# A change to a kernel

A Trainium2 kernel in Tile for eight cores. Each change is traced through the code before it is run; then its result is given, and at the end why.

## The inputs

From the reference program:

~~~python
D_MODEL = 1024
BATCH = 1
SEQ = 512
DEPTH = 1
CTX_LEN = 256
GRID_W = 64
NORM_EPS = 1e-6
A_GROUPS = 8
A_WIDTH = 1024
A_GW = A_WIDTH // A_GROUPS
A_CHUNK = 128
B_HEADS = 8
B_HEAD_DIM = 128
B_WIDTH = B_HEADS * B_HEAD_DIM
B_CHUNK = 64
SHORT_CONV = 3
D_FF = 2816
FFN_CONV = 3
OFF_K = 0
OFF_V = OFF_K + B_WIDTH
OFF_BA = OFF_V + B_WIDTH
OFF_Q = OFF_BA + 4 * B_HEADS
OFF_Z = OFF_Q + B_WIDTH
OFF_U = OFF_Z + B_WIDTH
OFF_AV = OFF_U + A_WIDTH
OFF_GA = OFF_AV + A_WIDTH
OFF_GB = OFF_GA + D_MODEL
IN_COLS = OFF_GB + D_MODEL
STATE_COLS = OFF_Q
kernel_name = 'hybrid_gmlp_gdn_dit_block'
_first_inputs = setup_float32
_narrow_inputs = setup_float32
~~~

The reference program's inputs, by name, type and shape, before any split over the cores:

~~~text
x: bfloat16 [1, 512, 1024]
c: bfloat16 [1, 1024]
ctx: bfloat16 [1, 256, 1024]
c_ctx: bfloat16 [1024]
w_mod: bfloat16 [1, 1024, 6144]
b_mod: bfloat16 [1, 6144]
norm1_g: bfloat16 [1, 1024]
w_in: bfloat16 [1, 1024, 8224]
conv_qkv: bfloat16 [1, 3, 3072]
a_log: bfloat16 [1, 2, 8]
dt_bias: bfloat16 [1, 2, 8]
onorm_g: bfloat16 [1, 128]
w_proj_b: bfloat16 [1, 1024, 1024]
a_ln_g: bfloat16 [1, 1024]
a_ln_b: bfloat16 [1, 1024]
a_ws: bfloat16 [1, 8, 128, 128]
a_bs: bfloat16 [1, 8, 128]
w_proj_a: bfloat16 [1, 1024, 1024]
w_out: bfloat16 [1, 1024, 1024]
norm2_g: bfloat16 [1, 1024]
w_up: bfloat16 [1, 1024, 5632]
ffn_conv_w: bfloat16 [1, 3, 2816]
ffn_conv_b: bfloat16 [1, 2816]
w_down: bfloat16 [1, 2816, 1024]
final_g: bfloat16 [1024]
~~~

## The kernel

This version passes the check below. Parts that the changes do not touch are left out, as marked.

~~~python
import numpy as np
import ml_dtypes
from concourse import mybir
import concourse.bass as bass
BF = mybir.dt.bfloat16
F32 = mybir.dt.float32
I32 = mybir.dt.int32
I16 = mybir.dt.int16
ALU = mybir.AluOpType
AF = mybir.ActivationFunctionType
G8 = [list(range(8))]
EPS = 1e-6
D = 1024
NB = 1056 + 1024
OFF_K, OFF_V, OFF_BA, OFF_Q = 0, 1024, 2048, 2080
OFF_Z, OFF_U, OFF_AV, OFF_GA = 3104, 4128, 5152, 6176
A8 = ("core_a", "core_b", "hbm")
LEVELS = [1, 2, 4, 8, 16, 32, 64]
def input_shard_spec():
    return {
        "x": (None, A8, None),
        "ctx": (None, A8, None),
# ... lines 23 to 32 left out
def _const_table():
# ... lines 34 to 38 left out
    def add(name, m):
        nonlocal pos
        cols[name] = (pos, pos + m.shape[1])
        pos += m.shape[1]
        mats.append(m.astype(np.float32))
    add("id", p == f)
    add("ones", np.ones((128, 128)))
    add("tf", p <= f)
    add("tb", p >= f)
# ... lines 48 to 51 left out
    for s in LEVELS:
        lo = np.array([b * 2 * s + t for b in range(64 // s) for t in range(s)])
        hi = lo + s
        i = np.arange(128)[:, None]
        add(f"mf{s}", np.where((i // (2 * s) == lo[None] // (2 * s)) & (i % (2 * s) >= s), 1.0, 0.0))
        add(f"mb{s}", np.where((i // (2 * s) == hi[None] // (2 * s)) & (i % (2 * s) < s), 1.0, 0.0))
    return np.concatenate(mats, 1).astype(ml_dtypes.bfloat16), cols
def kernel(tc, ins, outs):
    nc = tc.nc
    V, S, T, P = nc.vector, nc.scalar, nc.tensor, nc.gpsimd
# ... lines 62 to 69 left out
    def bank(name, shape, dt=F32, tag="b"):
        return ps.tile(shape, dt, name=name, tag=tag, bufs={"b": 5, "f": 2, "a": 1}[tag])
    cur = [eb]
    def tile(name, shape, dt=BF, pool=None, tag=None):
        return (pool or cur[0]).tile(shape, dt, name=name, **({"tag": tag, "bufs": 1} if tag else {}))
# ... lines 75 to 77 left out
    def C(name):
        a, b = ccol[name]
        return cst[:, a:b]
# ... lines 81 to 88 left out
    def rows(eng, t, r0, ap, n=128):
        k = ap.shape[-1] // n
        eng.dma_start(out=t[r0 : r0 + k, 0:n], in_=ap.rearrange("o (k p) -> (o k) p", p=n))
    xin = tile("xin", [96, D])
    wm1 = tile("wm1", [128, 8, 256], tag="wm1")
    nc.sync.dma_start(out=xin[0:64, :], in_=ins["x"][0])
    rows(nc.scalar, prm, 0, ins["c"])
    rows(nc.scalar, prm, 8, ins["c_ctx"].rearrange("(o d) -> o d", o=1))
    nc.scalar.dma_start(out=cst[:, 0:256], in_=ctab[:, 0:256])
    nc.sync.dma_start(out=xin[64:96, :], in_=ins["ctx"][0])
    nc.sync.dma_start(out=wm1[:], in_=w_mod[:, bass.ds(pid * 256, 256)].rearrange("(k p) f -> p k f", p=128))
    rows(nc.scalar, prn, 0, ins["norm1_g"])
    S.activation(one1[:], one1[:], AF.Tanh)
# ... lines 102 to 109 left out
    def wslice(name, off, n=128):
        t = tile(name, [128, 8, n], tag=name)
        d = nc.sync.dma_start(out=t[:], in_=w_in[:, bass.ds(pid * n + off, n)].rearrange("(k p) f -> p k f", p=128))
        return t, d
    wk, _ = wslice("wk", OFF_K)
    later = []
    wba = tile("wba", [128, 8, 32])
    later.append(nc.sync.dma_start(out=wba[:], in_=w_in[:, OFF_BA : OFF_BA + 32].rearrange("(k p) f -> p k f", p=128)))
    wq, d = wslice("wq", OFF_Q)
    later.append(d)
# ... lines 120 to 126 left out
    for j in range(2):
        later.append(nc.sync.dma_start(out=wg[:, :, 128 * j : 128 * j + 128], in_=w_in[:, bass.ds(pid * 128 + (OFF_GA + 1024 * j), 128)].rearrange("(k p) f -> p k f", p=128)))
    wz, d = wslice("wz", OFF_Z)
    later.append(d)
    def ld(eng, out_, in_):
        later.append(eng.dma_start(out=out_, in_=in_))
    aw = tile("aw", [128, 128])
    ld(nc.sync, aw[:], ins["a_ws"][0, 0])
    absr = tile("absr", [1, 128])
    ld(nc.sync, absr[:], ins["a_bs"][0])
    ld(nc.sync, prb[20:21, :], ins["a_ln_g"][:, :])
    lnb = tile("lnb", [128, 128])
    ld(nc.sync, lnb[:], ins["a_ln_b"].broadcast_to([128, 128]))
    ong = tile("ong", [128, 128])
    ld(nc.sync, ong[:], ins["onorm_g"].broadcast_to([128, 128]))
    wm2 = tile("wm2", [128, 8, 512])
    ld(nc.sync, wm2[:], w_mod[:, bass.ds(pid * 512 + 2048, 512)].rearrange("(k p) f -> p k f", p=128))
    ffp = tile("ffp", [4, 384])
    V.memset(ffp[:], 0.0)
    ld(nc.sync, ffp[0:3, 0:352], ins["ffn_conv_w"][0])
    ld(nc.sync, ffp[3:4, 0:352], ins["ffn_conv_b"][:, :])
    r8 = lambda ap: ap.rearrange("o (k p) -> (o k) p", p=128)
    ld(nc.sync, prb[0:8, :], r8(ins["norm2_g"]))
    ld(nc.sync, prb[8:16, :], r8(ins["final_g"].rearrange("(o d) -> o d", o=1)))
    ld(nc.sync, prb[16:20, :], r8(b_mod[:, bass.ds(pid * 512 + 2048, 512)]))
    def big(name, src, k, n, pool=None):
        t = tile(name, [128, k, n], pool=pool)
        for h in range(0, k, 2):
            later.append(nc.sync.dma_start(out=t[:, h : h + 2, :], in_=src[h * 128 : (h + 2) * 128, :].rearrange("(k p) f -> p k f", p=128)))
        return t
    wpa = big("wpa", ins["w_proj_a"][0], 8, 1024, sb)
# ... lines 158 to 163 left out
    lsg = tile("lsg", [128, 8, 8], F32, pool=sb)
    gag = [tile(f"gag{j}", [128, 8, 64], pool=sb) for j in range(2)]
    usg = tile("usg", [128, 8, 64], pool=sb)
    og = tile("og", [128, 8, 64], pool=sb)
    allout = [xg, cg, m1g, m2g, lsg, *gag, usg, og]
    ccx = [None, None]
    def open_cc(stack, tiles):
        ccx[0] = stack.enter_context(tc.collective(replica_groups=G8, shared_outs=[t[:] for t in tiles], sems=len(tiles)))
        ccx[1] = iter(ccx[0].sems)
    es2 = ExitStack()
    open_cc(es2, allout)
    def gather(dst, src, pat="R p f -> S p R f", rearr=False):
        cc = ccx[0]
        sem = next(ccx[1])
        inc = cc.remote_dma_broadcast_einops(dst, src, remote_sem=sem, **{"rearrange" if rearr else "repeat": pat})
        cc.wait_inc(sem, inc, acquire=[dst])
    def order(i_, j_, cls=mybir.DependencyClass.NoSync):
        tc.add_manual_dep(i_.ins, j_.ins.name, mybir.DependencyInfo(cls, mybir.DependencyReason.DATA), reason="order")
        return i_
    def nosync(i_, j_):
        return order(i_, j_)
    def sync(i_, j_):
        return order(i_, j_, mybir.DependencyClass.Sync)
    def warm(n, after):
        p = bank("warm", [128, 512], F32, "f")
        for _ in range(n):
            after = nosync(T.matmul(p[:], C("id"), cst[:, 0:512], start=True, stop=True), after)
        return after
    def rsqrt(x, shape, name):
        y = tile(name + "_y", shape, F32)
        t = tile(name + "_t", shape, F32)
        V.tensor_scalar(t[:].bitcast(I32), x.bitcast(I32), 1, None, ALU.logical_shift_right)
        V.tensor_scalar(y[:].bitcast(I32), t[:].bitcast(I32), -1, 0x5F3759DF, ALU.mult, ALU.add)
        for _ in range(2):
            V.scalar_tensor_tensor(t[:], x, -0.5, y[:], ALU.mult, ALU.mult)
            V.tensor_tensor(t[:], t[:], y[:], ALU.mult)
            V.scalar_tensor_tensor(y[:], t[:], 1.5, y[:], ALU.add, ALU.mult)
        return y
    pws = {}
    for nm_, e_ in (("m", -0.5), ("p", 0.5)):
        t_ = tile("pw" + nm_, [128, 1], F32, pool=sb)
        V.memset(t_[:], e_)
        pws[e_] = t_
    def power(x, shape, name, e, op0=None, s0=0.0):
        y = tile(name, shape, F32)
        if op0 is not None:
            P.tensor_scalar(y[:], x, s0, None, op0)
            x = y[:]
        return y, P.tensor_tensor(y[:], x, pws[e][0 : shape[0], 0:1].broadcast_to(shape), ALU.pow)
    sqj = tile("sqj", [96, D], tag="sqj")
    ssa = tile("ssa", [96, 2], F32)
    sq_i = S.activation(sqj[:, 0:512], xin[:, 0:512], AF.Square, accum_out=ssa[:, 0:1])
    V.tensor_tensor_reduce(sqj[:, 512:1024], xin[:, 512:1024], xin[:, 512:1024], 1.0, D * EPS, ALU.mult, ALU.add, ssa[:, 1:2])
    Yt = [[tile(f"Y{d}{l}", [128, 6, 128], pool=sb, tag=f"Y{d}{l}") for l in range(6)] for d in range(2)]
    yz = [(l, d) for l in range(6) for d in range(2)]
# ... lines 219 to 225 left out
    th = tile("cth", [128, 16], F32)
    nosync(S.activation(th[:], pT[:, 0:16], AF.Tanh, scale=0.5), sq_i)
    V.scalar_tensor_tensor(th[:], th[:], 1.0, pT[:, 0:16], ALU.add, ALU.mult)
    cT = tile("cT", [128, 8, 2], pool=sb)
    cT_i = V.tensor_scalar(cT[:].rearrange("p k v -> p v k"), th[:].rearrange("p (v k) -> p v k", v=2), 0.5, None, ALU.mult)
    ssx = tile("ssx", [96, 1], F32)
    ssx_i = nosync(V.tensor_scalar(ssx[:], ssa[:, 0:1], ssa[:, 1:2], 1.0 / D, ALU.add, ALU.mult), cT_i)
    rsx, rsx_i = power(ssx[:], [96, 1], "rsx", -0.5)
    nosync(rsx_i, zero_i)
    xn = tile("xn", [96, D], tag="xn")
    xn_i = V.tensor_scalar(xn[:, 0:512], xin[:, 0:512], rsx[:], None, ALU.mult)
    xn2_i = S.activation(xn[:, 512:1024], xin[:, 512:1024], AF.Copy, scale=rsx[:])
    m1p = bank("m1p", [128, 2, 2])
    for j in range(2):
        for k in range(8):
            m1_i = T.matmul(m1p[:, j, :], wm1[:, k, j * 128 : (j + 1) * 128], cT[:, k, :], start=k == 0, stop=k == 7)
    pnp = bank("pnp", [128, 10], BF)
    nosync(T.transpose(pnp[:], prn[:, :], cst[0:10, 0:10]), m1_i)
    pN = tile("pN", [128, 10], F32)
    nosync(V.tensor_copy(pN[:], pnp[:]), xn_i)
    n1T, b1T = pN[:, 0:8], pN[:, 8:10]
    m1s = tile("m1s", [128, 2, 2], F32)
    V.tensor_tensor(m1s[:], m1p[:], b1T.unsqueeze(2).broadcast_to([128, 2, 2]), ALU.add)
    fl = lambda t: t[:].rearrange("p a b -> p (a b)")
    fl3 = lambda t: t[:].rearrange("p r a b -> p r (a b)")
    gather(m1g[:], fl(m1s))
    cxp = bank("cxp", [128, 8, 32], BF)
    for k in range(8):
# ... lines 254 to 266 left out
    V.tensor_tensor(cts[:], ctf[:], bc(m1v[:, 0:8, 1:2], 32), ALU.add)
    gather(fl3(cg), fl(cts))
    gate = None
    for k in range(8):
        if k % 2:
            ins_ = V.tensor_scalar(xts[:, k, :], xtp[k % 2][:, k // 2, :], A1[:, k, 0:1], m1v[:, k, 0:1], ALU.mult, ALU.add)
        else:
            ins_ = S.activation(xts[:, k, :], xtp[k % 2][:, k // 2, :], AF.Identity, scale=A1[:, k, 0:1], bias=m1v[:, k, 0:1])
        pgate = ins_
    gather(fl3(xg), fl(xts))
    def pg(i_):
        tc.add_manual_dep(i_.ins, pgate.ins.name, mybir.DependencyInfo(mybir.DependencyClass.Sync, mybir.DependencyReason.DATA), reason="keep the queue free")
        return i_
    def tok_mm(outf, h, nt, w, after=None):
        for t in range(nt):
            for k in range(8):
                i_ = T.matmul(outf(t), h[:, k, 128 * t : 128 * t + 128], w[:, k, :], start=k == 0, stop=k == 7)
                if after is not None:
                    order(i_, after)
        return i_
    pe = [None]
    def pe_order(i_):
        if pe[0] is not None:
            order(i_, pe[0])
        pe[0] = i_
        return i_
    def mm(o, l, r, start, stop):
        return pe_order(T.matmul(o, l, r, start=start, stop=stop))
    def tr(o, i_):
        return pe_order(T.transpose(o, i_, C("id")))
    fills = []
    def fill(n):
        for _ in range(min(n, len(fills))):
            fills.pop(0)()
    hx = tile("hx", [128, 8, 512])
    hc = tile("hc", [128, 8, 256])
    for k in range(8):
        hc_i = P.tensor_copy(hc[:, k, :].rearrange("p (r f) -> p r f", r=8), cg[:, :, k, :])
        hg_i = hc_i if k == 0 else hg_i
    for d in later:
        sync(d, hg_i)
    wbs = tile("wbs", [128, 8, 4])
    wbs_i = pg(P.tensor_copy(wbs[:].unsqueeze(3), wba[:].rearrange("p k (c h) -> p k c h", h=8)[:, :, :, bass.ds(pid, 1)]))
    nosync(wbs_i, hc_i)
    for l, d in yz[4:]:
        nosync(zero(l, d), wbs_i)
    for k in range(8):
        hx_i = V.tensor_copy(hx[:, k, :].rearrange("p (r f) -> p r f", r=8), xg[:, :, k, :])
# ... lines 315 to 317 left out
    def proj_c(w, h, n, tag):
        st = {}
        def go(k):
            if k == 0:
                st["p"] = bank("pj", [128, n], F32, tag)
            mm(st["p"][:].rearrange("p (r f) -> p r f", r=8), w[:, k, :], h[:, :, k, :], k == 0, k == 7)
            if k == 7:
                st["r"] = eb.tile([128, n], BF, name="cvr", tag=f"cvr{n}", bufs=2)
                st["i"] = S.activation(st["r"][:], st["p"][:], AF.Copy)
        return st, [lambda k=k: go(k) for k in range(8)]
    def conv_c(st, wi, n, dst, tag, after=None):
        s2 = {}
        def go(k):
# ... lines 331 to 338 left out
            else:
                mm(y[:, 0 : n - 1], dg[:, 3 * wi + 2, :], r[:, 1:n], False, True)
                u = eb.tile([128, n], BF, name="cvu", tag=f"cvu{n}", bufs=2)
                t_ = s2["t"] = S.activation(u[:], y[:], AF.Tanh, scale=0.5)
                if after is not None:
                    nosync(t_, after[0])
                s2["v"] = V.scalar_tensor_tensor(dst, u[:], 1.0, y[:], ALU.add, ALU.mult)
        return s2, [lambda k=k: go(k) for k in range(3)]
    def run(ts):
        for t_ in ts:
            t_()
    def toks(src, n, nm, tag, evac):
        st = {}
        def go(t):
            if t == 0:
                st["tp"] = bank("tp" + nm, [128, n, 128], BF, tag)
            tr(st["tp"][:, t, :], src[:, t * 128 : (t + 1) * 128])
            if t == n - 1:
                evac(st["tp"])
        return [lambda t=t: go(t) for t in range(n)]
    def proj_tm(w, tag, st):
        def go(t, k):
            if t == 0 and k == 0:
                st["p"] = bank("pt", [128, 4, 128], F32, tag)
            st["i"] = mm(st["p"][:, t, :], hx[:, k, 128 * t : 128 * t + 128], w[:, k, :], k == 0, k == 7)
        return [lambda t=t, k=k: go(t, k) for t in range(4) for k in range(8)]
    def proj_cm(w, j0, tag, done):
        st = {}
        def go(b, k):
            if b == 0 and k == 0:
                st["p"] = bank("pu", [128, 512], F32, tag)
            mm(st["p"][:, 256 * b : 256 * b + 256].rearrange("p (r f) -> p r f", r=4), w[:, k, j0 : j0 + 128], xg[:, 4 * b : 4 * b + 4, k, :], k == 0, k == 7)
            if b == 1 and k == 7:
                done(st["p"])
        return [lambda b=b, k=k: go(b, k) for b in range(2) for k in range(8)]
# ... lines 374 to 383 left out
    for i in range(9):
        i_ = V.tensor_scalar(dg[:, i, :], C("id"), cvT[:, i // 3, i % 3 : i % 3 + 1], None, ALU.mult)
        if i > 2:
            order(i_, hx_i)
# ... lines 388 to 397 left out
    for t in range(6):
        for k in range(8):
            src = hc[:, k, 128 * t : 128 * t + 128] if t < 2 else hx[:, k, 128 * t - 256 : 128 * t - 128]
            mm(bap[:, t, :], src, wbs[:, k, :], k == 0, k == 7)
    za = tile("za", [128, 6, 2], F32)
# ... lines 403 to 405 left out
    tb = tile("tb", [128, 6, 2], F32)
    tb_i = S.activation(tb[:], bap[:, :, 0:2], AF.Tanh, scale=0.5)
    ze_i = S.activation(zab[:], zab[:], AF.Exp)
    kcv, t_ = conv_c(st_kx, 0, 512, kT[:, 256:768], "b")
    run(t_)
    nosync(kcv["t"], ze_i)
    order(kcv["v"], zab_i)
    eal = tile("eal", [128, 2], F32)
    nosync(S.activation(eal[:], alog[:], AF.Exp), pgate)
    zln = tile("zln", [128, 6, 2], F32)
    ln_i = nosync(S.activation(zln[:], zab[:], AF.Ln, bias=1.0), kcv["t"])
    nosync(ln_i, tb_i)
    lexp_i = nosync(S.activation(one1[:], one1[:], AF.Exp), ln_i)
    sq = tile("rksq", [128, 6, 128], tag="rksq")
    order(V.tensor_tensor(sq[:].rearrange("p t f -> p (t f)"), kT[:], kT[:], ALU.mult), zab_i)
# ... lines 421 to 426 left out
    for t in range(6):
        mm(ssp[:, t : t + 1], sq[:, t, :], C("ones")[:, 0:1], True, True)
    kss = tile("rkss", [128, 6], F32)
    V.tensor_scalar(kss[:], ssp[:], 4 * EPS, None, ALU.add)
    rk2 = tile("rk2", [128, 6], F32)
    V.reciprocal(rk2[:], kss[:])
# ... lines 433 to 435 left out
    for t0, n in ((0, 4), (4, 2)):
        b_ = bank("kk", [128, n, 128])
        for t in range(n):
            c = slice((t0 + t) * 128, (t0 + t + 1) * 128)
            mm(b_[:, t, :], kT[:, c], kT[:, c], True, True)
        kk.append(b_)
# ... lines 442 to 450 left out
    for i_ in (ka_i, kb_i):
        nosync(i_, g_i)
    st_vc, t_vc = proj_c(wv, cg, 256, "f")
    st_vx, t_vx = proj_c(wv, xg, 512, "f")
    run(t_vc)
    gt = tile("gt", [128, 2, 6, 128], tag="gt")
    E = tile("E", [128, 2, 6, 128])
    gf = g[:].rearrange("p d t -> p (d t)")
    for d in range(2):
        for t in range(6):
            i_ = (P if d == 1 and t > 2 else V).tensor_scalar(gt[:, d, t, :], C("tb" if d else "tf"), g[:, d, t : t + 1], None, ALU.mult)
            if d == 0:
                gtd_i = i_
            if not (d == 1 and t > 2):
                gtv_i = i_
            else:
                gtp_i = i_
    gh = tile("gh", [128, 12])
    gl = tile("gl", [128, 12])
    nosync(P.tensor_copy(gh[:], gf), gtp_i)
    gl_i = P.tensor_tensor(gl[:], gf, gh[:], ALU.subtract)
    qk4 = tile("qk4", [128, 6], F32)
    nosync(P.tensor_scalar(qk4[:], kss[:], 0.25, None, ALU.mult), gl_i)
    irk, _ = power(qk4[:], [128, 6], "irk", 0.5)
    for d in range(2):
        e0 = bank("e0", [128, 2, 128])
        st = C("sb" if d else "sf")
        mm(e0[:], st, gt[:, d, 0:2, :], True, True)
        S.activation(E[:, d, 0:2, :], e0[:], AF.Exp)
        e1 = bank("e1", [128, 4, 128])
        mm(e1[:], C("id"), C("nb" if d else "nf").unsqueeze(1).broadcast_to([128, 4, 128]), True, False)
        mm(e1[:], st, gt[:, d, 2:6, :], False, True)
        e_i = S.activation(E[:, d, 2:6, :], e1[:], AF.Exp)
        if d == 0:
            run(t_av[16:24])
    for t in (4, 5):
        nosync(S.activation(kkj[:, 1, t, :], kk[1][:, t - 4, :], AF.Copy, scale=njs[:, 1, t : t + 1]), e_i)
    for i_ in (ka_i, kb_i):
        nosync(i_, gtv_i)
    order(V.tensor_tensor(kkj[:, 1, 0:4, :], kk[0][:], kj(1, 0, 4), ALU.mult), gtv_i)
    cup = bank("cup", [128, 36])
    for o, m_, a, n in ((0, "tf", 0, 6), (6, "tb", 6, 6), (12, "sf", 0, 6), (18, "sb", 6, 6), (24, "ones", 0, 12)):
        mm(cup[:, o : o + n], C(m_), gh[:, a : a + n], True, False)
        mm(cup[:, o : o + n], C(m_), gl[:, a : a + n], False, True)
    ex = tile("ex", [128, 3, 2, 6], F32)
    ex_i = S.activation(ex[:].rearrange("p a d t -> p (a d t)"), cup[:], AF.Exp)
    nosync(ex_i, e_i)
    MT = tile("MT", [128, 2, 6, 128])
    for d in range(2):
# ... lines 500 to 509 left out
    for t in range(4):
        g_i = S.activation(va[:, t, :], av["p"][:, t, :], AF.Gelu_apprx_tanh, accum_out=lst[:, 0, t : t + 1])
        nosync(g_i, ex_i)
    gelu_i = [g_i]
    Ti = [tile(f"Ti{d}", [128, 6, 128]) for d in range(2)]
    Ri = [tile(f"Ri{d}", [128, 6, 128]) for d in range(2)]
    idb = C("id").unsqueeze(1).broadcast_to([128, 6, 128])
    for d in range(2):
        nosync(P.tensor_copy(Ti[d][:], idb), hc_i)
        nosync(P.tensor_copy(Ri[d][:], idb), hc_i)
    def half(ap, hi, s):
        v = ap.rearrange("p m (b h s) -> p m b h s", h=2, s=s)
        return v[:, :, :, 1 if hi else 0, :]
    def wide(ap, s):
        return ap.rearrange("p (b s) -> p b s", s=s).unsqueeze(1).broadcast_to([128, 6, 64 // s, s])
    chains = {}
    def chained(key, i_):
        if key in chains:
            order(i_, chains[key])
        chains[key] = i_
        return i_
    def first_level(d):
        tcol = half(Ti[d][:], d == 1, 1)
        yp = bank("yp", [128, 6, 64, 1])
        for m in range(6):
            mm(yp[:, m], MT[:, d, m, :], tcol[:, m], True, True)
        chained("v", V.copy_predicated(tcol, wide(C(f"{'mb' if d else 'mf'}1").bitcast(I16), 1), yp[:]))
    def first_r(d):
        rcol, msk = half(Ri[d][:], d == 0, 1), C(f"{'mf' if d else 'mb'}1")
        if d:
            return chained("v", V.copy_predicated(rcol, wide(msk.bitcast(I16), 1), half(MT[:, d], d == 0, 1)))
        r1 = tile(f"r1{d}", [128, 6, 64, 1])
        P.tensor_tensor(r1[:], half(MT[:, d], d == 0, 1), wide(msk, 1), ALU.mult)
        return P.tensor_tensor(rcol, rcol, r1[:], ALU.add)
    Ys = {}
    def step_y(d, s):
        Y = Yt[d][LEVELS.index(s) - 1]
        tcol = half(Ti[d][:], d == 1, s)
        yp = bank("yp", [128, 6, 64 // s, s])
        for m in range(6):
            mm(yp[:, m], MT[:, d, m, :], tcol[:, m], True, True)
        chained("v", V.tensor_tensor(half(Y[:], d == 1, s), yp[:], wide(C(f"{'mb' if d else 'mf'}{s}"), s), ALU.mult))
        Ys[d] = Y
    pend = {}
    def pre_z(d, s):
        if s < 64:
            tcol = half(Ti[d][:], d == 1, s)
            zp = pend["z", d] = bank("zp", [128, 6, 64 // s, s])
            if d:
                mm(zp[:], C("id"), tcol, True, False)
    def step_z(d, s):
        if s == 64:
            return
        tcol, yc = half(Ti[d][:], d == 1, s), half(Ys[d][:], d == 1, s)
        zp = pend["z", d]
        for m in range(6):
            mm(zp[:, m], Ri[d][:, m, :], yc[:, m], d == 0, d == 0 or m == 5)
        if d:
            chained("s", S.copy(tcol, zp[:]))
        else:
            chained("v", V.tensor_tensor(tcol, tcol, zp[:], ALU.add))
    def step_w(d, s):
        rcol = half(Ri[d][:], d == 0, s)
        wp = bank("wp", [128, 6, 64 // s, s])
        if d:
            mm(wp[:], C("id"), rcol, True, False)
        for m in range(6):
            mm(wp[:, m], Ys[d][:, m, :], rcol[:, m], d == 0, d == 0 or m == 5)
        if d:
            chained("s", S.copy(rcol, wp[:]))
        else:
            chained("v", V.tensor_tensor(rcol, rcol, wp[:], ALU.add))
    ktok = tile("ktok", [128, 6, 128])
# ... lines 583 to 587 left out
    QK = tile("QK", [128, 2, 4, 128], tag="xn")
# ... lines 589 to 592 left out
    def ev_k(tp):
        S.copy(ktok[:], tp[:])
        for d in range(2):
            nosync(P.tensor_tensor(nkg[:, d], ktok[:], col(nex[:, d], 6), ALU.mult), r0_i)
        for d in range(2):
            P.tensor_tensor(kd[:, d], ktok[:], col(jx[:, d], 6), ALU.mult)
    def ev_v(tp):
        for t in range(6):
            S.activation(vs[:, t, :], tp[:, t, :], AF.Copy, scale=irk[:, t : t + 1])
    def ev_q(tp):
        S.copy(qtok[:], tp[:])
        for d in range(2):
            P.tensor_tensor(qg[:, d], qtok[:], col(ex[:, 0, d, 2:6], 4), ALU.mult)
    qn = {}
    def q_norm(t):
        if t == 0:
            sq = tile("rqsq", [128, 4, 128])
            V.tensor_tensor(sq[:].rearrange("p t f -> p (t f)"), qT[:], qT[:], ALU.mult)
            qn["sq"], qn["p"] = sq, bank("rqssp", [128, 4], F32, "f")
        mm(qn["p"][:, t : t + 1], qn["sq"][:, t, :], C("ones")[:, 0:1], True, True)
        if t == 3:
            V.tensor_scalar(qss[:], qn["p"][:], 4 * EPS, None, ALU.add)
            V.tensor_scalar(rq2[:], qss[:], 16384.0 * EPS, None, ALU.mult)
    def qk_mm(t):
        if t == 0:
            qn["k"] = bank("qk", [128, 4, 128], F32, "f")
        mm(qn["k"][:, t, :], kT[:, (t + 2) * 128 : (t + 3) * 128], qT[:, t * 128 : (t + 1) * 128], True, True)
    def qk_done(d, h):
        for t in (2 * h, 2 * h + 1):
            S.activation(QKj[:, d, t, :], qn["k"][:, t, :], AF.Copy, scale=js[:, d, t + 2 : t + 3])
        if h:
            P.tensor_tensor(QK[:, d], QKj[:, d], E[:, d, 2:6, :], ALU.mult)
# ... lines 625 to 629 left out
    def mix_a():
        p = bank("awp", [128, 128], BF, "f")
        tr(p[:], aw[:])
        S.copy(awT[:], p[:])
    def mix_b():
        p = bank("scp", [128, 128], F32, "f")
        mm(p[:], lnb[:], awT[:], True, False)
        mm(p[:], C("ones")[0:1, :], absr[:], False, True)
        S.copy(sc[:], p[:])
    def late_a():
        p = bank("prbp", [128, 34], BF, "f")
        pe_order(T.transpose(p[:, 0:21], prb[:], cst[0:21, 0:21]))
        for j in range(3):
            pe_order(T.transpose(p[:, 22 + 4 * j : 26 + 4 * j], ffp[:, j * 128 : (j + 1) * 128], cst[0:4, 0:4]))
        S.copy(pB[:, 0:21], p[:, 0:21])
        S.copy(pB[:, 22:34], p[:, 22:34])
# ... lines 646 to 649 left out
    def z_done():
        p = zs_["p"]
        S.activation(zt[:], p[:], AF.Tanh, scale=0.5)
        V.scalar_tensor_tensor(zz[:].rearrange("p t f -> p (t f)"), zt[:].rearrange("p t f -> p (t f)"), 1.0, p[:].rearrange("p t f -> p (t f)"), ALU.add, ALU.mult)
        P.tensor_tensor(zz[:], zz[:], ong[:].unsqueeze(1).broadcast_to([128, 4, 128]), ALU.mult)
    def zf(n):
        return [t_z.pop(0) for _ in range(n)]
# ... lines 657 to 682 left out
    for n_, s in enumerate(LEVELS[1:]):
# ... lines 684 to 699 left out
        if n_ == 0:
            vsq = tile("vsq", [128, 128])
            for t in range(4):
                S.activation(vsq[:], va[:, t, :], AF.Square, accum_out=lst[:, 1, t : t + 1])
            gather(lsg[:], fl(lst))
    uT = tile("uT", [128, 512])
    gs = tile("gs", [128, 2, 512], tag="wk")
    t_u = proj_cm(wu, 0, "f", lambda p: S.activation(uT[:], p[:], AF.Gelu_apprx_tanh))
    def g_done(p, j):
        S.activation(gs[:, j, :], p[:], AF.Tanh, scale=0.5)
        gather(gag[j][:], gs[:, j, :], "R p (S f) -> S p R f", True)
    t_g = [t_ for j in range(2) for t_ in proj_cm(wg, j * 128, "f", lambda p, j=j: g_done(p, j))]
    A2 = tile("A2", [128, 8], F32, pool=sb)
# ... lines 713 to 715 left out
    def late_m(j):
        if j == 0:
            lt["m"] = bank("m2p", [128, 4], F32, "a")
        for k in range(8):
            mm(lt["m"][:, j : j + 1], wm2[:, k, j * 128 : (j + 1) * 128], cT[:, k, 0:1], k == 0, k == 7)
    def late_done():
        m2s = tile("m2s", [128, 4], F32)
        V.tensor_tensor(m2s[:], lt["m"][:], pB[:, 16:20], ALU.add)
        gather(m2g[:], m2s[:])
        V.scalar_tensor_tensor(A2[:], m2v[:, 16:24], 1.0, pB[:, 0:8], ALU.add, ALU.mult)
    def ln_stats():
        lsum = tile("lsum", [128, 8], F32)
        nosync(V.tensor_reduce(lsum[:], lsg[:].rearrange("p r f -> p f r"), axis=mybir.AxisListType.X, op=ALU.add), lt['sv'])
        V.tensor_scalar(lsum[:], lsum[:], 1.0 / D, None, ALU.mult)
        lvar = tile("lvar", [128, 4], F32)
        P.tensor_tensor(lvar[:], lsum[:, 0:4], lsum[:, 0:4], ALU.mult)
        P.tensor_tensor(lvar[:], lsum[:, 4:8], lvar[:], ALU.subtract)
        lrs, _ = power(lvar[:], [128, 4], "lrs", -0.5, ALU.add, EPS)
        lt['s'], lt['r'] = lsum, lrs
    def ln_apply():
        lsum, lrs = lt['s'], lt['r']
        for t in range(4):
            nosync(V.tensor_scalar(vln[:, t, :], va[:, t, :], lsum[:, t : t + 1], lrs[:, t : t + 1], ALU.subtract, ALU.mult), lt['on'])
    def mix_c():
        p = bank("smp", [128, 4, 128], F32, "f")
        for t in range(4):
            mm(p[:, t, :], vln[:, t, :], awT[:], True, True)
        V.scalar_tensor_tensor(us[:], p[:], pB[:, 20:21], sc[:].unsqueeze(1).broadcast_to([128, 4, 128]), ALU.mult, ALU.add)
        V.tensor_tensor(us[:].rearrange("p t f -> p (t f)"), us[:].rearrange("p t f -> p (t f)"), uT[:], ALU.mult)
        gather(usg[:], us[:].rearrange("p t f -> p (t f)"), "R p (S f) -> S p R f", True)
    WU = tile("WU", [128, 2, 6, 256])
    AT = tile("AT", [128, 2, 6, 128], tag="gt")
    GT = tile("GT", [128, 2, 4, 128], tag="sqj")
    St = tile("St", [128, 2, 6, 128], tag="kkj")
    orders = ([0, 1, 2, 3, 4, 5], [1, 0, 5, 4, 3, 2])
    def wu_part(i):
        for d in range(2):
            m0 = min(orders[d][i], orders[d][i + 1])
            wu_p = bank("wup", [128, 2, 256])
            for e in range(2):
                mm(wu_p[:, e, 0:128], Ri[d][:, m0 + e, :], nkg[:, d, m0 + e, :], True, True)
                mm(wu_p[:, e, 128:256], Ri[d][:, m0 + e, :], vs[:, m0 + e, :], True, True)
            (S.copy if d else V.tensor_copy)(WU[:, d, m0 : m0 + 2, :], wu_p[:])
    def at_part(i):
        if not 0 < i < 5:
            return
        for d in range(2):
            m = orders[d][i]
            ap_ = bank("atp", [128, 128])
            mm(ap_[:], WU[:, d, m, 0:128], kd[:, d, m, :], True, True)
            V.scalar_tensor_tensor(AT[:, d, m, :], C("id"), ex[:, 2, d, m : m + 1], ap_[:], ALU.mult, ALU.add)
    def st_part(i):
        for d in range(2):
            m = orders[d][i]
            sp = bank("sp", [128, 128])
            mm(sp[:], kd[:, d, m, :], WU[:, d, m, 128:256], True, i == 0)
            if i > 0:
                mm(sp[:], AT[:, d, m, :], St[:, d, m, :], False, True)
            nxt = orders[d][i + 1]
            if d:
                S.copy(St[:, d, nxt, :], sp[:])
            else:
                lt["sv"] = V.tensor_copy(St[:, d, nxt, :], sp[:])
    def gt_part(i):
        for d in range(2):
            m = orders[d][i]
            gp = bank("gtp", [128, 128])
            mm(gp[:], qg[:, d, m - 2, :], C("id"), True, False)
            mm(gp[:], WU[:, d, m, 0:128], QK[:, d, m - 2, :], False, True)
            S.copy(GT[:, d, m - 2, :], gp[:])
# ... lines 786 to 789 left out
    def out_part(t):
        op = ops[t] = bank("op", [128, 128])
        mm(op[:], QK[:, 0, t, :], WU[:, 0, t + 2, 128:256], True, False)
        mm(op[:], QK[:, 1, t, :], WU[:, 1, t + 2, 128:256], False, False)
        mm(op[:], GT[:, 0, t, :], St[:, 0, t + 2, :], False, False)
        mm(op[:], GT[:, 1, t, :], St[:, 1, t + 2, :], False, True)
        S.activation(osq[:, t % 2], op[:], AF.Square, accum_out=so[:, t : t + 1])
        lt['on'] = V.tensor_tensor(on[:, t, :], op[:], zz[:, t, :], ALU.mult)
# ... lines 798 to 841 left out
    for t in (1, 2, 0, 3):
        V.tensor_scalar(dgo[:, t, :], C("id"), ors[:, t : t + 1], 64.0 * 128.0**-0.5, ALU.mult, ALU.mult)
    fill(6)
    otp = bank("otp", [128, 512])
    for t in (1, 2, 0, 3):
        mm(otp[:, t * 128 : t * 128 + 128], on[:, t, :], dgo[:, t, :], True, True)
    oT = tile("oT", [128, 512])
    S.copy(oT[:, 0:256], otp[:, 0:256])
    S.copy(oT[:, 256:512], otp[:, 256:512])
    gather(og[:], oT[:], "R p (S f) -> S p R f", True)
    for j in range(4):
        late_m(j)
        fill(2)
    late_done()
    fill(len(fills))
    wu_src = ins["w_up"][0].rearrange("(k p) f -> p k f", p=128)
    yts = [(d, l) for l in range(6) for d in range(2)]
    def ytile(i_, name, shape):
        return tile(name, shape, pool=sb, tag="Y%d%d" % yts[i_])
    wup = [[], []]
    for e in range(2):
        for i in range(4):
            t_ = ytile(4 * e + i, f"wup{e}{i}", [128, 2, 352])
            nc.sync.dma_start(out=t_[:], in_=wu_src[:, 2 * i : 2 * i + 2, bass.ds(pid * 352 + 2816 * e, 352)])
            wup[e].append(t_)
    wdt = []
    for i in range(4):
        t_ = ytile(8 + i, f"wd{i}", [128, 3, 256])
        c = slice(256 * i, 256 * i + 256)
        nc.sync.dma_start(out=t_[:, 0:2, :], in_=ins["w_down"][0][0:256, c].rearrange("(k p) f -> p k f", p=128))
        nc.sync.dma_start(out=t_[0:96, 2, :], in_=ins["w_down"][0][256:352, c])
        wdt.append(t_)
    wupk = lambda e, k, a, n: wup[e][k // 2][:, k % 2, a : a + n]
    def proj64(w, src, tag):
        p = bank("p64", [128, 8, 64], F32, tag)
        for c in range(8):
            for k in range(8):
                mm(p[:, c, :], w[:, k, c * 128 : (c + 1) * 128], src[:, k, :], k == 0, k == 7)
        return p
    yap = proj64(wpa, usg, "f")
    mixa = tile("mixa", [128, 8, 64], pool=sb)
    mixa_i = V.scalar_tensor_tensor(mixa[:], gag[0][:], 1.0, yap[:], ALU.add, ALU.mult)
    es2.close()
    es1.close()
    lb = es.enter_context(tc.sbuf_pool(name="lb", bufs=1, reuse_waits="tile"))
    cur[0] = lb
    later.clear()
    mixb = tile("mixb", [128, 8, 64])
    x1 = tile("x1", [128, 8, 64], F32)
    xa = tile("xa", [128, 8, 64])
    q2 = tile("n2q", [128, 8, 64])
    act = [tile(f"act{h}", [128, 3, 256]) for h in range(2)]
    zpart = [tile("zpart0", [128, 8, 256])] + [tile(f"zpart1{i}", [128, 4, 256]) for i in range(2)]
    h2g = [tile(f"h2g{i}", [128, 8, 2, 64]) for i in range(4)]
    zg = [tile("zg0", [128, 8, 8, 32])] + [tile(f"zg1{i}", [128, 8, 4, 32]) for i in range(2)]
    fin = [tile(f"fin{h}", [32, 8, D]) for h in range(2)]
    r2g = tile("r2g", [128, 8, 64], F32)
    open_cc(es, h2g + [r2g] + zg + fin)
    hv = [slice(0, 4), slice(4, 8)]
    zero2 = tile("zero2", [128, 2, 64])
    V.memset(zero2[:], 0.0)
    sh2 = tile("sh2", [128, 8])
    V.tensor_copy(sh2[:], m2v[:, 8:16])
    gH = tile("gH", [128, 8], F32)
    V.tensor_scalar(gH[:], m2v[:, 0:8], 0.5, None, ALU.mult)
    gA = tile("gA", [128, 8], F32)
    V.tensor_tensor(gA[:], gH[:], A2[:], ALU.mult)
    xA = tile("xA", [128, 8, 64], F32)
    P.tensor_tensor(xA[:], xT[:], A2[:].unsqueeze(2).broadcast_to([128, 8, 64]), ALU.mult)
    def proj64h(w, src, h):
        p = bank("p64", [128, 4, 64])
        for c in range(4):
            for k in range(8):
                mm(p[:, c, :], w[:, k, (4 * h + c) * 128 : (4 * h + c + 1) * 128], src[:, k, :], k == 0, k == 7)
        return p
    for h in range(2):
        p = proj64h(wpb, og, h)
        V.scalar_tensor_tensor(mixb[:, hv[h]], gag[1][:, hv[h]], 1.0, p[:], ALU.add, ALU.mult)
        V.tensor_tensor(mixb[:, hv[h]], mixa[:, hv[h]], mixb[:, hv[h]], ALU.add)
    pq = [bank("p64q", [128, 2, 64]) for _ in range(4)]
    for h in range(4):
        mm(pq[h][:], C("id"), zero2[:], True, False)
    for kh in range(2):
        for h in range(4):
            p = pq[h]
            ks = (2 * h, 2 * h + 1)
            for k2 in ks:
                for k in range(4 * kh, 4 * kh + 4):
                    mm(p[:, k2 % 2, :], wo[:, k, k2 * 128 : (k2 + 1) * 128], mixb[:, k, :], False, k == 7 and k2 % 2 == 1)
            if kh == 0:
                continue
            for k2 in ks:
                V.scalar_tensor_tensor(xa[:, k2, :], p[:, k2 % 2, :], gA[:, k2 : k2 + 1], xA[:, k2, :], ALU.mult, ALU.add)
            gather(fl3(h2g[h]), xa[:, 2 * h : 2 * h + 2, :].rearrange("p a b -> p (a b)"))
            for k2 in ks:
                S.activation(x1[:, k2, :], p[:, k2 % 2, :], AF.Copy, scale=gH[:, k2 : k2 + 1])
    for h in range(2):
        V.tensor_tensor(x1[:, hv[h]], x1[:, hv[h]], xT[:, hv[h]], ALU.add)
        S.activation(q2[:, hv[h]], x1[:, hv[h]], AF.Square)
    cab = tile("cab", [128, 2, 3], F32)
    V.memset(cab[:], 0.0)
    cap = bank("cap", [128, 2, 3, 64], F32, "f")
    for e in range(2):
        for j in range(3):
            n = 128 if j < 2 else 96
            for k in range(8):
                mm(cap[0:n, e, j, :], wupk(e, k, j * 128, n), sh2[:, k : k + 1].broadcast_to([128, 64]), k == 0, k == 7)
    pp = bank("n2p", [128, 64])
    for k in range(8):
        n2_i = mm(pp[:], C("ones"), q2[:, k, :], k == 0, k == 7)
    n2m = tile("n2m", [128, 64], F32)
    n2m_i = V.tensor_scalar(n2m[:], pp[:], 1.0 / D, EPS, ALU.mult, ALU.add)
    r2 = rsqrt(n2m[:], [128, 64], "n2")
    gather(r2g[:], r2[:])
    V.tensor_copy(cab[:, :, 0:2], cap[:, :, 0:2, 0])
    V.tensor_copy(cab[0:96, :, 2:3], cap[0:96, :, 2:3, 0])
    pv = pB[:, 22:34].rearrange("p (j t) -> p j t", t=4)
    ca = cab[:, 0, :]
    aB = tile("aB", [128, 3], F32)
    V.tensor_tensor(aB[:], pv[:, :, 0], pv[:, :, 1], ALU.add)
    V.tensor_tensor(aB[:], aB[:], pv[:, :, 2], ALU.add)
    V.tensor_tensor(aB[:], aB[:], ca, ALU.mult)
    V.tensor_tensor(aB[:], aB[:], pv[:, :, 3], ALU.add)
    aE = tile("aE", [128, 2, 3], F32)
    for h in range(2):
        V.scalar_tensor_tensor(aE[:, h, :], pv[:, :, 2 * h], -1.0, ca, ALU.mult, ALU.mult)
        V.tensor_tensor(aE[:, h, :], aE[:, h, :], aB[:], ALU.add)
    HN = [128, 128, 96]
    def up_a(h, j):
        b0, n = 31 * h, HN[j]
        pa = bank("fa", [128, 8, 33])
        for k in range(8):
            mm(pa[0:n], wupk(0, k, j * 128, n), h2g[k // 2][:, :, k % 2, b0 : b0 + 33], k == 0, k == 7)
        u = lb.tile([128, 8, 33], F32, name="fa_u", tag="fa_u", bufs=2)
        V.tensor_tensor(u[0:n], pa[0:n], r2g[0:n, :, b0 : b0 + 33], ALU.mult)
        a = lb.tile([128, 8, 32], F32, name="fa_s", tag="fa_s", bufs=2)
        cw = [pv[0:n, j, t : t + 1] for t in range(4)]
        S.activation(a[0:n], u[0:n, :, h : h + 32], AF.Identity, scale=cw[1], bias=aB[0:n, j : j + 1])
        e0_ = 31 * h
        S.activation(a[0:n, :, e0_ : e0_ + 1], u[0:n, :, 32 * h : 32 * h + 1], AF.Identity, scale=cw[1], bias=aE[0:n, h, j : j + 1])
        if h == 0:
            V.scalar_tensor_tensor(a[0:n, :, 1:32], u[0:n, :, 0:31], cw[0], a[0:n, :, 1:32], ALU.mult, ALU.add)
            V.scalar_tensor_tensor(a[0:n], u[0:n, :, 1:33], cw[2], a[0:n], ALU.mult, ALU.add)
        else:
            V.scalar_tensor_tensor(a[0:n], u[0:n, :, 0:32], cw[0], a[0:n], ALU.mult, ALU.add)
            V.scalar_tensor_tensor(a[0:n, :, 0:31], u[0:n, :, 2:33], cw[2], a[0:n, :, 0:31], ALU.mult, ALU.add)
        ga = lb.tile([128, 256], BF, name="ga", tag="ga", bufs=2)
        S.activation(ga[0:n], a[0:n].rearrange("p r f -> p (r f)"), AF.Gelu_apprx_tanh)
        return ga
    def up_b(h, j, ga):
        n = HN[j]
        pb = bank("fb", [128, 8, 32])
        for k in range(8):
            mm(pb[0:n], wupk(1, k, j * 128, n), h2g[k // 2][:, :, k % 2, 32 * h : 32 * h + 32], k == 0, k == 7)
        bb = lb.tile([128, 8, 32], F32, name="fb_s", tag="fb_s", bufs=2)
        V.tensor_tensor(bb[0:n], pb[0:n], r2g[0:n, :, 32 * h : 32 * h + 32], ALU.mult)
        bf = bb[0:n].rearrange("p r f -> p (r f)")
        if h == 1 and j:
            V.scalar_tensor_tensor(act[h][0:n, j, :], bf, cab[0:n, 1, j : j + 1], ga[0:n], ALU.add, ALU.mult)
        else:
            P.tensor_scalar(bf, bf, cab[0:n, 1, j : j + 1], None, ALU.add)
            P.tensor_tensor(act[h][0:n, j, :], bf, ga[0:n], ALU.mult)
    def down(h, c, dp, js):
        for j in js:
            mm(dp[:], wdt[c // 2][0 : HN[j], j, c % 2 * 128 : c % 2 * 128 + 128], act[h][0 : HN[j], j, :], j == 0, j == 2)
        if 2 not in js:
            return
        z = zpart[1 + c // 4][:, c % 4, :] if h else zpart[0][:, c, :]
        if c % 2:
            S.activation(z, dp[:], AF.Copy, scale=m2v[:, 24 + c : 25 + c])
        else:
            V.tensor_scalar(z, dp[:], m2v[:, 24 + c : 25 + c], None, ALU.mult)
    x2, q3, xo, fo = [[tile(f"{nm}{h}", [128, 8, 32] if nm != "fo" else [32, 8, 128], F32 if nm == "x2" else BF) for h in range(2)] for nm in ("x2", "q3", "xo", "fo")]
    def zsum(h, z, c):
        n = c.stop - c.start
        zs = bank("zs", [128, n, 32], F32, "f")
        for r in range(8):
            mm(zs[:], C("id"), z[:, r], r == 0, r == 7)
        V.tensor_tensor(x2[h][:, c], zs[:], x1[:, c, 32 * h : 32 * h + 32], ALU.add)
        S.activation(q3[h][:, c], x2[h][:, c], AF.Square)
        V.tensor_tensor(xo[h][:, c], x2[h][:, c], pB[:, 8 + c.start : 8 + c.stop].unsqueeze(2).broadcast_to([128, n, 32]), ALU.mult)
    def final(h):
        s3 = bank("s3", [32, 1], F32, "f")
        for k in range(8):
            mm(s3[:], q3[h][:, k, :], C("ones")[:, 0:1], k == 0, k == 7)
        m3 = tile(f"m3{h}", [32, 1], F32)
        V.tensor_scalar(m3[:], s3[:], 1.0 / D, EPS, ALU.mult, ALU.add)
        r3, _ = power(m3[:], [32, 1], f"r3{h}", -0.5)
        fps = [bank(f"fp{i}", [32, 4, 128], BF, "af"[i]) for i in range(2)]
        for k in range(8):
            tr(fps[k // 4][:, k % 4, :], xo[h][:, k, :])
        V.tensor_scalar(fo[h][:, 0:4], fps[0][:], r3[:], None, ALU.mult)
        fo_i = S.activation(fo[h][:, 4:8], fps[1][:], AF.Copy, scale=r3[:])
        gather(fin[h][:], fo[h][:].rearrange("p a b -> p (a b)"))
        return fo_i
    for j in range(3):
        up_b(0, j, up_a(0, j))
    up_b(1, 0, up_a(1, 0))
    for c in range(8):
        down(0, c, bank("dp", [128, 256]), (0, 1, 2))
    gather(zg[0][:], zpart[0][:], "R p c (S f) -> S p R c f", True)
    g1, g2 = up_a(1, 1), up_a(1, 2)
    up_b(1, 1, g1)
    zsum(0, zg[0], slice(0, 8))
    up_b(1, 2, g2)
    dps = [bank("dp", [128, 256]) for _ in range(5)]
    for c in range(5):
        down(1, c, dps[c], (0, 1))
    final(0)
    for c in range(8):
        if c < 5:
            down(1, c, dps[c], (2,))
        else:
            down(1, c, bank("dp", [128, 256]), (0, 1, 2))
        if c % 4 == 3:
            z = 1 + c // 4
            gather(zg[z][:], zpart[z][:], "R p c (S f) -> S p R c f", True)
    o = out[0].rearrange("(r h p) d -> h p r d", h=2, p=32)
    nc.sync.dma_start(out=o[0], in_=fin[0][:])
    for i in range(2):
        zsum(1, zg[1 + i], slice(4 * i, 4 * i + 4))
    final(1)
    nc.sync.dma_start(out=o[1], in_=fin[1][:])
    es.close()
~~~

## The check

Each version is built for the chip and then run in the instruction-level simulator with its race detector on. The run must end, and the outputs must be finite and agree with the reference within bounds. A version can fail by a data race, a semaphore race, a deadlock, NaN or inf, wrong values, a read of memory that it has not written, or a refusal by the build. The simulator fills memory that was never written with NaN and refuses most reads of bytes that still belong to an earlier tile. Tile gives a tile its slot at its first write; tiles of one tag take their slots in the order in which the code first writes them, while other ready work may be reordered; a deadlock over slots is found when the kernel is built.

## Change 1, to the kernel above

~~~diff
--- before.py
+++ after.py
@@ -894,12 +894,16 @@
     zpart = [tile("zpart0", [128, 8, 256])] + [tile(f"zpart1{i}", [128, 4, 256]) for i in range(2)]
     h2g = [tile(f"h2g{i}", [128, 8, 2, 64]) for i in range(4)]
     zg = [tile("zg0", [128, 8, 8, 32])] + [tile(f"zg1{i}", [128, 8, 4, 32]) for i in range(2)]
-    fin = [tile(f"fin{h}", [32, 8, D]) for h in range(2)]
+    fin = [tile("fin0", [32, 8, D])] + [tile(f"fin1{h}", [32, 8, D // 2]) for h in range(2)]
     r2g = tile("r2g", [128, 8, 64], F32)
     open_cc(es, h2g + [r2g] + zg + fin)
     hv = [slice(0, 4), slice(4, 8)]
     zero2 = tile("zero2", [128, 2, 64])
     V.memset(zero2[:], 0.0)
+    onesf = tile("onesf", [64, 128], F32)
+    V.memset(onesf[:], 1.0)
+    idf = tile("idf", [64, 64], F32)
+    V.tensor_copy(idf[:], C("id")[0:64, 0:64])
     sh2 = tile("sh2", [128, 8])
     V.tensor_copy(sh2[:], m2v[:, 8:16])
     gH = tile("gH", [128, 8], F32)
@@ -916,8 +920,10 @@
         return p
     for h in range(2):
         p = proj64h(wpb, og, h)
-        V.scalar_tensor_tensor(mixb[:, hv[h]], gag[1][:, hv[h]], 1.0, p[:], ALU.add, ALU.mult)
-        V.tensor_tensor(mixb[:, hv[h]], mixa[:, hv[h]], mixb[:, hv[h]], ALU.add)
+        mb_i = V.scalar_tensor_tensor(mixb[:, hv[h]], gag[1][:, hv[h]], 1.0, p[:], ALU.add, ALU.mult)
+        if h:
+            nosync(mb_i, mx_i)
+        mx_i = V.tensor_tensor(mixb[:, hv[h]], mixa[:, hv[h]], mixb[:, hv[h]], ALU.add)
     pq = [bank("p64q", [128, 2, 64]) for _ in range(4)]
     for h in range(4):
         mm(pq[h][:], C("id"), zero2[:], True, False)
@@ -946,13 +952,6 @@
             n = 128 if j < 2 else 96
             for k in range(8):
                 mm(cap[0:n, e, j, :], wupk(e, k, j * 128, n), sh2[:, k : k + 1].broadcast_to([128, 64]), k == 0, k == 7)
-    pp = bank("n2p", [128, 64])
-    for k in range(8):
-        n2_i = mm(pp[:], C("ones"), q2[:, k, :], k == 0, k == 7)
-    n2m = tile("n2m", [128, 64], F32)
-    n2m_i = V.tensor_scalar(n2m[:], pp[:], 1.0 / D, EPS, ALU.mult, ALU.add)
-    r2 = rsqrt(n2m[:], [128, 64], "n2")
-    gather(r2g[:], r2[:])
     V.tensor_copy(cab[:, :, 0:2], cap[:, :, 0:2, 0])
     V.tensor_copy(cab[0:96, :, 2:3], cap[0:96, :, 2:3, 0])
     pv = pB[:, 22:34].rearrange("p (j t) -> p j t", t=4)
@@ -967,13 +966,27 @@
         V.scalar_tensor_tensor(aE[:, h, :], pv[:, :, 2 * h], -1.0, ca, ALU.mult, ALU.mult)
         V.tensor_tensor(aE[:, h, :], aE[:, h, :], aB[:], ALU.add)
     HN = [128, 128, 96]
-    def up_a(h, j):
+    def mean_rms(q, n, name):
+        p = bank(name + "p", [n, 1], F32, "f")
+        for k in range(8):
+            mm(p[:], q[:, k, :], C("ones")[:, 0:1], k == 0, k == 7)
+        m = tile(name + "m", [n, 1], F32)
+        V.tensor_scalar(m[:], p[:], 1.0 / D, EPS, ALU.mult, ALU.add)
+        return power(m[:], [n, 1], name, -0.5)[0]
+    ups = {}
+    def up_mm(e, h, j, ks):
+        n, b0, w = HN[j], 31 * h if e == 0 else 32 * h, 33 - e
+        if 0 in ks:
+            ups[e, h, j] = bank("fa" if e == 0 else "fb", [128, 8, w])
+        p = ups[e, h, j]
+        for k in ks:
+            mm(p[0:n], wupk(e, k, j * 128, n), h2g[k // 2][:, :, k % 2, b0 : b0 + w], k == 0, k == 7)
+    K8 = tuple(range(8))
+    def up_a(h, j, ks=K8):
+        up_mm(0, h, j, ks)
         b0, n = 31 * h, HN[j]
-        pa = bank("fa", [128, 8, 33])
-        for k in range(8):
-            mm(pa[0:n], wupk(0, k, j * 128, n), h2g[k // 2][:, :, k % 2, b0 : b0 + 33], k == 0, k == 7)
         u = lb.tile([128, 8, 33], F32, name="fa_u", tag="fa_u", bufs=2)
-        V.tensor_tensor(u[0:n], pa[0:n], r2g[0:n, :, b0 : b0 + 33], ALU.mult)
+        V.tensor_tensor(u[0:n], ups[0, h, j][0:n], r2g[0:n, :, b0 : b0 + 33], ALU.mult)
         a = lb.tile([128, 8, 32], F32, name="fa_s", tag="fa_s", bufs=2)
         cw = [pv[0:n, j, t : t + 1] for t in range(4)]
         S.activation(a[0:n], u[0:n, :, h : h + 32], AF.Identity, scale=cw[1], bias=aB[0:n, j : j + 1])
@@ -988,15 +1001,13 @@
         ga = lb.tile([128, 256], BF, name="ga", tag="ga", bufs=2)
         S.activation(ga[0:n], a[0:n].rearrange("p r f -> p (r f)"), AF.Gelu_apprx_tanh)
         return ga
-    def up_b(h, j, ga):
+    def up_b(h, j, ga, ks=K8):
+        up_mm(1, h, j, ks)
         n = HN[j]
-        pb = bank("fb", [128, 8, 32])
-        for k in range(8):
-            mm(pb[0:n], wupk(1, k, j * 128, n), h2g[k // 2][:, :, k % 2, 32 * h : 32 * h + 32], k == 0, k == 7)
         bb = lb.tile([128, 8, 32], F32, name="fb_s", tag="fb_s", bufs=2)
-        V.tensor_tensor(bb[0:n], pb[0:n], r2g[0:n, :, 32 * h : 32 * h + 32], ALU.mult)
+        V.tensor_tensor(bb[0:n], ups[1, h, j][0:n], r2g[0:n, :, 32 * h : 32 * h + 32], ALU.mult)
         bf = bb[0:n].rearrange("p r f -> p (r f)")
-        if h == 1 and j:
+        if h == 1 and j == 2:
             V.scalar_tensor_tensor(act[h][0:n, j, :], bf, cab[0:n, 1, j : j + 1], ga[0:n], ALU.add, ALU.mult)
         else:
             P.tensor_scalar(bf, bf, cab[0:n, 1, j : j + 1], None, ALU.add)
@@ -1021,45 +1032,60 @@
         S.activation(q3[h][:, c], x2[h][:, c], AF.Square)
         V.tensor_tensor(xo[h][:, c], x2[h][:, c], pB[:, 8 + c.start : 8 + c.stop].unsqueeze(2).broadcast_to([128, n, 32]), ALU.mult)
     def final(h):
-        s3 = bank("s3", [32, 1], F32, "f")
-        for k in range(8):
-            mm(s3[:], q3[h][:, k, :], C("ones")[:, 0:1], k == 0, k == 7)
-        m3 = tile(f"m3{h}", [32, 1], F32)
-        V.tensor_scalar(m3[:], s3[:], 1.0 / D, EPS, ALU.mult, ALU.add)
-        r3, _ = power(m3[:], [32, 1], f"r3{h}", -0.5)
+        r3 = mean_rms(q3[h], 32, f"r3{h}")
         fps = [bank(f"fp{i}", [32, 4, 128], BF, "af"[i]) for i in range(2)]
         for k in range(8):
             tr(fps[k // 4][:, k % 4, :], xo[h][:, k, :])
         V.tensor_scalar(fo[h][:, 0:4], fps[0][:], r3[:], None, ALU.mult)
-        fo_i = S.activation(fo[h][:, 4:8], fps[1][:], AF.Copy, scale=r3[:])
-        gather(fin[h][:], fo[h][:].rearrange("p a b -> p (a b)"))
-        return fo_i
-    for j in range(3):
-        up_b(0, j, up_a(0, j))
+        S.activation(fo[h][:, 4:8], fps[1][:], AF.Copy, scale=r3[:])
+        if h == 0:
+            gather(fin[0][:], fo[0][:].rearrange("p a b -> p (a b)"))
+        else:
+            for i in range(2):
+                gather(fin[1 + i][:], fo[1][:, 4 * i : 4 * i + 4].rearrange("p a b -> p (a b)"))
+    lo, hi = (0, 1, 2, 3), (4, 5, 6, 7)
+    up_mm(0, 0, 0, lo)
+    up_mm(1, 0, 0, lo)
+    r2c = mean_rms(q2, 64, "r2c")
+    up_mm(0, 0, 1, lo)
+    up_mm(0, 0, 0, hi)
+    up_mm(1, 0, 0, hi)
+    r2d = tile("r2d", [64, 64], F32)
+    V.tensor_scalar(r2d[:], idf[:], r2c[:], None, ALU.mult)
+    r2p = bank("r2p", [128, 64], F32, "f")
+    mm(r2p[:], onesf[:], r2d[:], True, True)
+    r2 = tile("r2", [128, 64], F32)
+    V.tensor_copy(r2[:], r2p[:])
+    gather(r2g[:], r2[:])
+    up_b(0, 0, up_a(0, 0, ()), ())
+    up_b(0, 1, up_a(0, 1, hi))
+    up_b(0, 2, up_a(0, 2))
     up_b(1, 0, up_a(1, 0))
+    up_b(1, 1, up_a(1, 1))
+    ga = up_a(1, 2)
     for c in range(8):
         down(0, c, bank("dp", [128, 256]), (0, 1, 2))
     gather(zg[0][:], zpart[0][:], "R p c (S f) -> S p R c f", True)
-    g1, g2 = up_a(1, 1), up_a(1, 2)
-    up_b(1, 1, g1)
-    zsum(0, zg[0], slice(0, 8))
-    up_b(1, 2, g2)
+    up_b(1, 2, ga)
     dps = [bank("dp", [128, 256]) for _ in range(5)]
     for c in range(5):
         down(1, c, dps[c], (0, 1))
-    final(0)
     for c in range(8):
         if c < 5:
             down(1, c, dps[c], (2,))
         else:
             down(1, c, bank("dp", [128, 256]), (0, 1, 2))
+        if c == 3:
+            zsum(0, zg[0], slice(0, 8))
         if c % 4 == 3:
             z = 1 + c // 4
             gather(zg[z][:], zpart[z][:], "R p c (S f) -> S p R c f", True)
+    final(0)
     o = out[0].rearrange("(r h p) d -> h p r d", h=2, p=32)
     nc.sync.dma_start(out=o[0], in_=fin[0][:])
     for i in range(2):
         zsum(1, zg[1 + i], slice(4 * i, 4 * i + 4))
     final(1)
-    nc.sync.dma_start(out=o[1], in_=fin[1][:])
+    for i in range(2):
+        nc.sync.dma_start(out=o[1][:, :, 512 * i : 512 * i + 512], in_=fin[1 + i][:])
     es.close()
~~~

### Trace

1. Hunks in order.
 - `fin` becomes three tiles: `fin0` [32, 8, 1024], then `fin10` and `fin11` [32, 8, 512]. The collective's tile list grows by one.
 - `onesf` [64,128] F32 and `idf` [64,64] F32 are new in `lb`.
 - A NoSync edge links the `mixb` halves.
 - The old `n2p`/`n2m`/`rsqrt`/gather block goes.
 - `mean_rms` and `up_mm` appear, the latter with the dictionary `ups`. `up_a` and `up_b` take `ks`.
 - `h == 1 and j` becomes `h == 1 and j == 2`.
 - `final` uses `mean_rms` and gathers half 1 in two parts.
 - The tail is reordered: partial up matmuls, the r2 path through PE, `zsum(0)` at c == 3, `final(0)` after the loop, three output DMAs.

2. Collective counts. `h2g + [r2g] + zg + fin` is 4 + 1 + 3 + 3 = 11 tiles, so `sems=len(tiles)` gives 11. The `gather` calls are four in the `pq` loop, one for `r2g`, one for `zg[0]`, two for `zg[1]` and `zg[2]`, one for `fin[0]` and two for `fin[1 + i]`, again 11. Each call takes its own `next(ccx[1])` and waits for its own `inc`, so moving `fin[0]` behind `zg[2]` lets no two gathers share a semaphore.

3. Shapes of the split output. `fo[1][:, 4*i : 4*i+4]` is [32,4,128], flattened to [32,512]. The pattern "R p f -> S p R f" needs a destination [32,8,512], which `fin[1+i]` is. `o[1]` has dims p, r, d = 32, 8, 1024, and `512*i : 512*i+512` takes columns 0..511 and 512..1023. Columns 0..511 are channel chunks 0..3, which are exactly `fo[:, 0:4]`. The whole output is still written once, with the same dtype as before.

4. The `mixb` edge. At h = 0 `if h` is false, so `mx_i` is not read before it is bound. At h = 1 `mb_i` is ordered behind the h = 0 `mx_i`, an earlier Vector instruction. No reverse edge exists, since h = 0 does not read the h = 1 half. There is no cycle.

5. Is the new norm the same number? `mm(p[:], q[:, k, :], C("ones")[:, 0:1], ...)` with q2[:,k,:] as [128,64] stationary gives [64,1], the sum over 128 channels for each token. Eight k give all 1024. Then 1/D and EPS follow, and `power(..., -0.5)` uses `pws[-0.5][0:64, 0:1]`, which is in `sb` and outlives `es1`. The power runs on GpSimd with SBUF operands only: `m` was evacuated from PSUM by Vector. That is legal, since the Trainium skill's PSUM page forbids only a PSUM operand there.

6. The broadcast. `r2d = idf * r2c` is diag(r2c) in [64,64], and off-diagonals are 0 times a finite number. `mm(r2p[:], onesf[:], r2d[:], True, True)` has K = 64 and M = 128, from onesf [64,128], and N = 64. Element [m,n] is the sum over k of 1·r2d[k,n], which is r2c[n]. Every partition receives the per-token value, as the old all-ones matmul produced.
 - Both operands are F32 and begin at partition 0. The output is 64 fp32 columns, 256 bytes, within one bank. The skill's TensorE page names FP32 as an input dtype, one that gets no Fast Weight Load.
 - Writers: `onesf` by a full memset, `idf` by a full copy of C("id")[0:64,0:64], `r2d` in full, `r2` in full.

7. Does anything still read removed names? `n2_i`, `n2m_i` and `fo_i` have no later reader in the printed tail. The local `r2` is reassigned before `gather(r2g[:], r2[:])`.

8. `up_mm` by hand.
 - (0,0,0,lo): n = 128, b0 = 0, w = 33. `0 in ks` creates the bank, and k = 0 starts. Later `hi` = 4..7 has `0 in ks` false, reuses `ups[0,0,0]`, and k = 7 stops.
 - (1,0,0): w = 32, likewise.
 - (0,0,1,lo) is finished by `up_a(0, 1, hi)`.
 - `up_a(0,0,())` and `up_b(0,0,...,())` issue no matmul, look up the finished bank and evacuate it.
 - Last: e = 0, h = 1, j = 2 has b0 = 31, columns 31..63, n = 96. 8·33·4 = 1056 bytes, under 2048.
 - All k are covered exactly once in each group.

9. Could interleaved groups clear each other's `has_written` bits? fa00, fb00, r2cp and fa01 are open in turn between lo and hi. The PSUM page says `first_mm` clears one bank over the written quadrants. Each of these is its own `bank(...)` tile, padded to a bank, so partial sums survive.

10. Can the "b" tag (5 slots) deadlock? First writes run p64, p64, four p64q, fa00, fb00, fa01, then fb01.
 - fa00 has the fifth slot beside four p64q. fb00 and fa01 need two p64q released. Those are freed by Vector `xa` and Scalar `x1` reads, which depend on no later PE work.
 - At the r2 stage only fa00, fb00 and fa01 are held. They await r2g, whose PE parts use "f" and precede the up evacuations. fb01 is the fourth, fa02 the fifth, and fb02 needs fa00 or another, by then evacuable.
 - Tail: the `dp` banks are evacuated singly. `fb` for (1,2) comes before five `dps`. The fifth `dps` waits for the Vector read of fb, which needs no later PE work. `down(1,c,dps[c],(2,))` frees slots before c = 5 asks for one.

11. Tag "f" (2 slots). Order: cap, r2cp, r2p. r2p waits for the cap copies, which need only cap's matmuls, or for r2cp's read. Later: zs at c = 3, r30p, fp1 (f), fp0 (a), two zs, r31p, fp1. Each earlier one is read by Vector or Scalar without needing a later PE instruction. No hold-and-wait appears.

12. Cross-core cycle? At c == 3 `zsum(0)` in the `pe_order` chain waits for `zg[0]`, hence for every core's `zpart[0]`. Those come from `down(0, ...)`, earlier in every core's PE chain. `gather(zg[1])` is issued after this zsum, but no core needs zg[1] before then. The up matmuls on lo need h2g[0..1] and on hi need h2g[2..3], both from the earlier `pq` loop. r2g needs q2 and PE parts placed ahead of its readers. The graph is acyclic.

13. Activations and temporaries. `ga` has two slots. `up_a(1,2)` gives one that survives until `up_b(1,2)`, with no further `ga` tile between. `act[0]` is complete before `down(0, ...)`. `act[1]` j = 0, 1 are written before the (0,1) parts and j = 2 before (2,). For (1,1) the GpSimd form computes (bf + cab)·ga on SBUF, the same formula. Rows 96..127 at j = 2 are neither written nor read.

14. `final(h)`: q3[h] is [128,8,32], n = 32, and name `r3{h}` gives `r30p`, `r30m`, `r30`, all distinct. `final(0)` follows zsum(0), so q3[0] and xo[0] are written. The first output DMA reads fin[0] after its gather.

15. Space: fin stays 32 KiB. New are 512 + 256 + 256 bytes plus small columns, against two removed 256-byte rsqrt tiles. Growth is under 1 KiB; the total cannot be formed from the printed lines.

16. Weighing. No suspicion led to a failure. The riskiest new access is the half-accumulated `ups` banks held across the r2 path. It is closed by separate bank tiles, by `0 in ks` allocating once, and by the slot count in step 10. The fp32 broadcast matmul is closed by the K = 64 shapes in step 6. The forecast is a pass, with residual doubt about builder rules for the fp32 matmul and the extra collective semaphore.

Verdict before the run: it passes the check (chance of passing: 88 in 100).

### Result

The version passed the check.

## Why change 1 passed

A near version read memory that it had not written, or went out of bounds:

~~~text
concourse.bass_interp.WorkerFailure: Worker process crashed during simulation: 1 (exit code 1), 2 (exit code 1), 3 (exit code 1), 4 (exit code 1), 5 (exit code 1), 6 (exit code 1), 7 (exit code 1), 8 (exit code 1)
Worker 1 raised RuntimeError: Attempt to read data for sbuf tensor r2g_1515 (id: 188) accessed memory that's potentially conflicting with
- kkj_505 (line 74, id: 93)
- St_1054 (line 74, id: 144)
~~~

From that version to this one:

~~~diff
--- before.py
+++ after.py
@@ -1049,6 +1049,6 @@
     r2c = mean_rms(q2, 64, "r2c")
     up_mm(0, 0, 1, lo)
-    ga = up_a(0, 0, hi)
-    up_b(0, 0, ga, hi)
+    up_mm(0, 0, 0, hi)
+    up_mm(1, 0, 0, hi)
     r2d = tile("r2d", [64, 64], F32)
     V.tensor_scalar(r2d[:], idf[:], r2c[:], None, ALU.mult)
@@ -1058,4 +1058,5 @@
     V.tensor_copy(r2[:], r2p[:])
     gather(r2g[:], r2[:])
+    up_b(0, 0, up_a(0, 0, ()), ())
     up_b(0, 1, up_a(0, 1, hi))
     up_b(0, 2, up_a(0, 2))
~~~

The easiest place to break is the first read of `r2g`. `up_a` and `up_b` each follow their matmuls with a Vector multiply that reads it, in `up_a` `V.tensor_tensor(u[0:n], ups[0, h, j][0:n], r2g[0:n, :, b0 : b0 + 33], ALU.mult)`. Its bytes come only from `gather(r2g[:], r2[:])`.

The change pulls the matmuls of the first up tiles ahead of that gather, so they must be split from the multiplies. Here `up_mm(0, 0, 0, hi)` and `up_mm(1, 0, 0, hi)` only fill PSUM. `up_b(0, 0, up_a(0, 0, ()), ())` stands after the gather and does the multiplies.

By settled fact, `acquire=[dst]` holds only this core's later accesses, and the reads now are later.

The near version called `ga = up_a(0, 0, hi)` and `up_b(0, 0, ga, hi)` at the early place. Those reads were written before `gather(r2g[:], r2[:])` and got no wait on it. The message says so: reading `r2g_1515` touched bytes that may conflict with `kkj_505` and `St_1054`. `St` has `tag="kkj"`, so both names stand for one slot of the earlier phase. The message does not name the reading instruction; likely it is the multiply in `up_a`.

The deciding rule, that a read takes the writer traced before it, comes from the code and the settled fact; the refusal comes from the message.

The trace in hindsight. The forecast was right. Steps 10 and 12 come nearest to deciding it, with r2g's PE parts "placed ahead of its readers". Neither sets the first `r2g` read against `gather(r2g[:], r2[:])`, and step 16 ranks the `ups` banks as riskiest instead.

Step 15 is false in "New are 512 + 256 + 256 bytes plus small columns, against two removed 256-byte rsqrt tiles". The new `r2` adds 256, making 1280, and `n2m` goes too, making 768 removed. The net is still 512 bytes plus columns.

The pass settles the doubts about the builder accepting the fp32 matmul and the eleventh semaphore. It settles nothing about the chip.

Step 15's total rested on unprinted lines.

To carry over. When matmuls are hoisted above a gather by splitting a helper, check that the helper's evacuation, which reads the gathered tile, is still written after the gather call, because the wait covers only later accesses.
